# A change to a kernel

A Trainium2 kernel in raw Bass. Each change is traced through the code before it is run; then its result is given, and at the end why.

## The inputs

From the reference program:

~~~python
D_MODEL = 1024
BATCH = 1
SEQ = 512
DEPTH = 1
DEC_BATCH = 1
DEC_SEQ = 1024
PAST_LEN = 128
HEAD_DIM = 64
N_ATTN_HEADS = 8
ATTN_WIDTH = N_ATTN_HEADS * HEAD_DIM
ROT_DIM = HEAD_DIM // 4
ROPE_THETA = 500000.0
DILATED_PATTERNS = ((128, 1), (512, 4), (2048, 16))
N_SSM_HEADS = 8
SSM_HEAD_DIM = 64
SSM_WIDTH = N_SSM_HEADS * SSM_HEAD_DIM
SSM_GROUPS = 2
D_STATE = 128
CONV_K = 5
CHUNK = 128
CONV_CH = SSM_WIDTH + 2 * SSM_GROUPS * D_STATE
MIX_WIDTH = ATTN_WIDTH + SSM_WIDTH
IN_SIZES = (ATTN_WIDTH, ATTN_WIDTH, ATTN_WIDTH, SSM_WIDTH, SSM_WIDTH,
            SSM_GROUPS * D_STATE, SSM_GROUPS * D_STATE, N_SSM_HEADS, N_SSM_HEADS)
IN_WIDTH = 3 * ATTN_WIDTH + 2 * SSM_WIDTH + 2 * SSM_GROUPS * D_STATE + 2 * N_SSM_HEADS
N_EXPERTS = 16
CAPACITY_FACTOR = 2
D_FF_EXPERT = 2816
ALPHA = (2.0 * DEPTH) ** 0.25
BETA = (8.0 * DEPTH) ** -0.25
LN_EPS = 1e-5
RMS_EPS = 1e-5
kernel_name = 'hybrid_dilated_attn_ssd_ec_moe_encoder'
~~~

The reference program's inputs, by name, type and shape:

~~~text
x_prompt: float32 [1, 512, 1024]
x_sample: float32 [1, 1024, 1024]
w_in: float32 [1, 1024, 3088]
conv_w: float32 [1, 5, 1024]
conv_b: float32 [1, 1024]
dt_bias: float32 [1, 2, 8]
a_log: float32 [1, 2, 8]
d_skip: float32 [1, 8]
ssm_norm_w: float32 [1, 512]
w_out: float32 [1, 1024, 1024]
ln1_g: float32 [1, 1024]
ln1_b: float32 [1, 1024]
w_router: float32 [1, 1024, 16]
w_gate: float32 [1, 16, 1024, 2816]
w_up: float32 [1, 16, 1024, 2816]
w_down: float32 [1, 16, 2816, 1024]
ln2_g: float32 [1, 1024]
ln2_b: float32 [1, 1024]
~~~

## The kernel

This version passes the check below. Parts that the changes do not touch are left out, as marked.

~~~python
from contextlib import ExitStack
import numpy as np
import concourse.bass as bass
from concourse import mybir
F32 = mybir.dt.float32
F32R = mybir.dt.float32r
U32 = mybir.dt.uint32
ALU = mybir.AluOpType
ACT = mybir.ActivationFunctionType
P = 128
SEQS = (512, 1024)
TOK = sum(SEQS)
NT = TOK // P
FIRST_TILE = (0, SEQS[0] // P)
CLS = 4
# ... lines 16 to 18 left out
HEADS, HD = 8, 64
# ... lines 20 to 34 left out
SPAN = 512
LISTS, LIST = TOK // SPAN, 32
# ... lines 37 to 41 left out
class Mem:
# ... lines 43 to 45 left out
    def sb(self, name, shape, dt=F32):
        return self.ctx.enter_context(self.nc.sbuf_tensor(f"{self.tag}_{name}", shape, dt))
    def ps(self, name, shape, dt=F32):
        return self.ctx.enter_context(self.nc.psum_tensor(f"{self.tag}_{name}", shape, dt))
    def sem(self, name):
        sem = self.ctx.enter_context(self.nc.semaphore(f"{self.tag}_{name}"))
        self.numbers.append(sem.num)
        return sem
    def sems(self, name, n=2):
        return [self.sem(f"{name}{i}") for i in range(n)]
def by_class(of):
    return of.rearrange("p (r c) -> p c r", c=CLS)
def thirds(of):
    return of.rearrange("p (a b) -> p a b", a=CLS)
def thirds_by_class(of):
    return of.rearrange("p a (r c) -> p c a r", c=CLS)
def by_third(of):
    return of.rearrange("p c (a r) -> p c a r", a=CLS)
def first_head(res):
    n, half = TOK // CLS, D // 2
    return {"q2": res["whi"][:, 0:CLS, 0:n], "qc": res["whi"][:, CLS:, 0:n],
            "k2": res["whi"][:, 0:CLS, half:half + n + 2 * EDGE], "klo": res["whi"][:, CLS:, half:half + n + 2 * EDGE]}
# ... lines 68 to 70 left out
def stage_project(nc, dram, res):
    XB, QK, V, Z = (0, 1), (2, 3), 4, 5
    NW = 6
    SLICE = 512
    ZW = SLICE + NDT
    ZH = ZW // 2
    BANKS = 6
    RW = TOK + 4 * (CONV_K // 2)
    CW = RW - (CONV_K - 1)
    STARTS = (2, 2 + SEQS[0] + 4, 2 + SEQS[0] + 4 + 512)
    FIRST_COL = (4 * 512, 4 * 512 + 512, 0, 512, 1024, 1536)
    FIRST_PARTS = (slice(0, 1), slice(1, 2), slice(2, 4), slice(4, 6), slice(6, KD))
    FIRST_GROUPS = ((0, 0), (1, 0), (2, 0), (3, 0), (0, 1), (0, 2), (1, 1), (1, 2), (2, 1), (2, 2), (3, 1), (3, 2))
    FIRST_BANKS = (0, 1, 2, 3, 4, 5, 6, 7, 0, 1, 4, 5)
# ... lines 85 to 91 stand in the diff
    TO_END = 0
    OUT_W = 512
    OUT_PARTS = KD * D // OUT_W
    ROPE_STEPS = 6
    def width(n):
        return ZW if n == V else SLICE
    def x_high(k, toks):
        if toks.stop <= SPLIT:
            return res["whi"][:, k, toks]
        return xhi[:, k, toks.start - SPLIT:toks.stop - SPLIT]
    def x_low(k, toks):
        if toks.stop <= SPLIT:
            return res["whi"][:, k, SPLIT + toks.start:SPLIT + toks.stop]
# ... lines 105 to 113 left out
        before = [group_xb(*of) + 1 for of in order[:order.index((c, g))] if bank_xb(*of) == bank_xb(c, g)]
# ... lines 115 to 126 left out
    with ExitStack() as ctx:
        m = Mem(nc, ctx, "prj")
        xhi = m.sb("xhi", [P, KD, TOK - SPLIT], F32R)
        xlo = m.sb("xlo", [P, KD, TOK - SPLIT], F32R)
# ... lines 131 to 133 left out
        raw0 = res["early"][:, 0:2 * TOK].rearrange("p (n t) -> p n t", n=2)
# ... lines 135 to 142 left out
        head = first_head(res)
        xst = [share[:, KD * 512 * s:KD * 512 * s + KD * 512].rearrange("p (k t) -> p k t", k=KD) for s in range(2)]
        raw = [share[:, RW * s:RW * s + RW] for s in range(2)]
        acc = share[:, 2 * RW:2 * RW + CW]
        w1, w2, w3, w4 = (share[:, NT * NDT * i:NT * NDT * i + NT * NDT].rearrange("p (t n) -> p t n", t=NT) for i in range(4))
        late = KD * 512 + 1024
        vt = [share[:, late + AW * s:late + AW * s + AW] for s in range(2)]
        late += 2 * AW
        qkT = [share[:, late + 512 * s:late + 512 * s + 512].rearrange("p (i t) -> p i t", t=P) for s in range(2)]
        late += 2 * 512
        qk = [share[:, late + 512 * s:late + 512 * s + 512].rearrange("p (h e) -> p h e", e=HD) for s in range(2)]
        zt = [m.sb(f"zt{s}", [P, SLICE]) for s in range(2)]
# ... lines 155 to 161 stand in the diff
        w_first = m.sems("w_first", len(FIRST_PARTS))
        lead = m.sem("lead")
        x_in = m.sems("x_in")
        w_in = m.sems("w_in")
        x_hi = m.sem("x_hi")
        x_lo = m.sem("x_lo")
        w_hi = m.sem("w_hi")
        w_lo = m.sem("w_lo")
        w_free = m.sem("w_free")
        main_mm = m.sem("main_mm")
        evicted = m.sem("evicted")
        conv_step = m.sem("conv_step")
# ... lines 174 to 189 left out
        last_out = res["prj_last_out"]
# ... lines 191 to 201 left out
        def _(sp):
# ... lines 203 to 224 left out
                sp.dma_start(out_part(dram["wlo"], q), osl[q % 2][:].bitcast(F32)).then_inc(out_out[q % 2], 16)
                out_load(q + 2)
            for n in range(1, NW):
                for ks in halves:
                    sp.wait_ge(w_lo, KD * (n - 1) + ks.stop)
                    weights(n, ks)
                if n == V:
                    sp.dma_start(wraw[:, :, SLICE:ZW], w_src[:, :, 4 * 512 + CONV_CH:]).then_inc(w_in[V % 2], 16)
                    out_load(0)
                    out_load(1)
                    for q in range(OUT_PARTS // 2):
                        out_store(q)
# ... lines 237 to 242 stand in the diff
                for half in range(2):
                    sp.dma_start(raw0[HD * half:HD * half + HD, n, :], dram["qkT"][n * AW:n * AW + HD, :]).then_inc(raw0_in, 16)
            for s in range(2):
                sp.wait_ge(out_out[s], 32 * OUT_PARTS // 2)
            sp.wait_ge(raw0_in, 64)
            t = NT - 1
            sp.wait_ge(evicted, group_tok(Z, t) + 1)
            sp.dma_start(dram["z"][P * t:P * t + P, :], zt[t % 2][:]).then_inc(last_out, 16)
        @block.tensor
        def _(pe):
            def terms(out, hi, lo, mhi, mlo, k):
                pe.matmul(out, hi, mhi, start=(k == 0), stop=False)
# ... lines 255 to 297 left out
            def turn(j):
                if j == 0:
                    pe.wait_ge(const_in, 96)
# ... lines 301 to 303 left out
                for i in range(KD // 2):
                    mm = pe.transpose(ps[:, BANKS + j % 2, P * i:P * i + P],
                                      qk[j % 2][:, 2 * i:2 * i + 2, :].rearrange("p a e -> p (a e)"), ident[:])
                mm.then_inc(tr_mm, 1)
            def sums():
                pe.wait_ge(const_in, 96)
# ... lines 310 to 337 left out
            turn_over(pe, ps[:, m_ % BANKS, :], whi[:, 0, 0:P], xhi[:, 0, 0:512], SPARE_END)
        @block.scalar
        def _(act):
# ... lines 341 to 430 left out
            for n in range(2, NW):
                for t in range(NT):
# ... lines 433 to 445 left out
                    if n == Z and t == HEAD_KEYS:
                        act.wait_ge(raw0_in, 64)
                        act.copy(head["k2"][:, :, EDGE:EDGE + TOK // CLS], by_class(raw0[:, 1, :])).then_inc(k0_hi, 1)
# ... lines 449 to 454 left out
        def _(dve):
# ... lines 456 to 491 left out
            def steps():
# ... lines 493 to 521 left out
                keys = slice(EDGE, EDGE + TOK // CLS)
# ... lines 523 to 530 left out
                to = run_table(res)
                for d in range(2):
                    dve.tensor_copy(to[:, :, :, d, 0, :].bitcast(F32R), run[d]).then_inc(run_step, 1)
                    dve.tensor_tensor(less[d], log[d], run[d], ALU.subtract).then_inc(run_step, 1)
                for d in range(2):
                    dve.wait_ge(run_step, 2 * d + 2)
                    dve.tensor_tensor(to[:, :, :, d, 1, :].bitcast(F32R), run[d], to[:, :, :, d, 0, :], ALU.subtract).then_inc(run_step, 1)
                    dve.tensor_copy(to[:, :, :, d, 2, :].bitcast(F32R), less[d]).then_inc(run_step, 1)
                for d in range(2):
                    dve.wait_ge(run_step, 2 * d + 6)
                    dve.tensor_tensor(to[:, :, :, d, 3, :].bitcast(F32R), less[d], to[:, :, :, d, 2, :], ALU.subtract).then_inc(run_step, 1)
# ... lines 542 to 556 left out
            dve.wait_ge(const_in, 96)
# ... lines 558 to 583 left out
        def _(pool):
            pool.dma_start(cs[:], dram["rope"]).then_inc(const_in, 16)
            pool.dma_start(convw[:], dram["conv"]).then_inc(const_in, 16)
            pool.dma_start(ident[:], dram["ident"]).then_inc(const_in, 16)
            for to, name in ((tri, "tri"), (dtb, "dt_bias"), (alog, "a_log")):
                pool.dma_start(to[:], dram[name]).then_inc(const_in, 16)
# ... lines 590 to 629 left out
def stage_attend(nc, dram, res):
# ... lines 631 to 633 left out
    V_LOADS = 16 * (3 * CLS + TOK // (P * CLS))
    PAD = 64
    GRP = 512
    WIN = 2 * P
    SPARE_START, SPARE_VALUES, SPARE_END = 3, 2, 2
    AHEAD = 3
    DEEP = AHEAD + 1
    QR, KR = P // CLS, PAD // CLS
    RUN = TOK // CLS
    FULL = RUN + 2 * KR
    def variant(j):
        return 0 if j in FIRST_TILE else 2 if j + 1 in (FIRST_TILE[1], NT) else 1
    def classes(j):
        g, c = j // CLS, j % CLS
        q = (c, slice(P * g, P * g + P))
        if g == 0:
            return q, (c, slice(KR, KR + P)), 1, P
        return q, (c, slice(KR + P, KR + RUN)), 2, P if g == 1 else 0
    with ExitStack() as ctx:
        m = Mem(nc, ctx, "att")
        raw = [res["early"][:, 0:2 * TOK].rearrange("p (n t) -> p n t", n=2), m.sb("raw1", [P, 2, TOK])]
        head = first_head(res)
        q2 = [head["q2"], m.sb("q21", [P, CLS, RUN], F32R)[:]]
        qc = [head["qc"], m.sb("qc1", [P, CLS, RUN], F32R)[:]]
        k2 = [head["k2"], m.sb("k21", [P, CLS, FULL], F32R)[:]]
        klo = [head["klo"], m.sb("klo1", [P, CLS, FULL], F32R)[:]]
# ... lines 660 to 667 stand in the diff
        neg = [m.sb(f"neg{s}", [P, 2, WIN]) for s in range(DEEP)]
        probs = [m.sb(f"probs{s}", [P, 2, WIN]) for s in range(DEEP)]
        pT = [m.sb(f"pT{s}", [P, 4, P]) for s in range(2)]
        sc = [m.ps(f"sc{s}", [P, 2, WIN]) for s in range(DEEP)]
# ... lines 672 to 678 stand in the diff
        v_in = m.sems("v_in")
        pads = m.sem("pads")
        split_done = m.sem("split_done")
        score_mm = m.sem("score_mm")
        masked = m.sem("masked")
        exp_done = m.sem("exp_done")
        tr_mm = m.sem("tr_mm")
        copied = m.sems("copied")
        pv_mm = m.sem("pv_mm")
        taken = m.sem("taken")
# ... lines 689 to 695 stand in the diff
        held_sp = res["held_sp"]
        held_pool = res["held_pool"]
        held_dve = res["held_dve"]
        block = ctx.enter_context(nc.Block())
        def heads(eng, body):
            for h in range(HEADS):
                body(h, h // 2, h % 2, h == HEADS - 1)
        def queries(q, j):
            per = RUN // P
            return q[:, j // per, P * (j % per):P * (j % per) + P]
        def window(k, j):
            return k[:, :, QR * j:QR * j + 2 * QR].rearrange("p c (i r) -> p i c r", i=2)
        @block.sync
        def _(sp):
# ... lines 710 to 716 left out
            for hh in range(HEADS // 2):
                for s in range(2):
                    h = 2 * hh + s
                    if h > 1:
                        load_raw(h, s)
                    if h > 0:
                        sp.wait_ge(pv_mm, ITEMS * h + ITEMS)
                    of = dram["v"][:, h * HD:h * HD + HD]
                    if h > 0:
                        sp.sem_inc(held_sp, 1)
                    for c in range(CLS):
                        at = QR * c
                        sp.dma_start(vn[s][at:at + QR, 1:NT, :],
                                     of[PAD:TOK - PAD, :].rearrange("(t r c) e -> c r t e", c=CLS, r=QR)[c]).then_inc(v_in[s], 16)
                    if h == 0:
                        sp.wait_ge(pads, 2)
# ... lines 733 to 739 stand in the diff
                                         of[GRP * g:GRP * g + GRP, :].rearrange("(r c) e -> r c e", c=CLS)).then_inc(v_in[s], 16)
            for n in range(2):
                sp.wait_ge(rows_out[n], 16 * NT + 16 * NT - 16 * n)
            sp.wait_ge(res["prj_last_out"], 16)
            for to, name in ((res["tri"], "tri"), (res["dsk"], "d_skip"), (res["normw"], "norm_w")):
                sp.dma_start(to[:], dram[name]).then_inc(rest_in, 16)
            sp.wait_ge(split_done, SPLITS * HEADS + SPLITS)
            for t in range(2):
                sp.dma_start(xb[t], dram["xbc"].rearrange("(c p) t -> p c t", p=P)[:, :, P * t:P * t + P]).then_inc(xb_in, 16)
            last = PV0 // 2 * (HEADS - 1)
            for j in range(NT):
                g, c = j // CLS, j % CLS
                sp.wait_ge(taken, 2 + last + j + 1)
                sp.dma_start(dram["att2"][GRP * g:GRP * g + GRP, :].rearrange("(r c) f -> r c f", c=CLS)[:, c, :],
                             att[:, 1, j, :]).then_inc(comb_out, 16)
            sp.wait_ge(exp_done, DEEP + ITEMS * HEADS)
            for g in range(TOK // GRP):
                sp.dma_start(dram["ml"][GRP * g:GRP * g + GRP, :].rearrange("(r c) f -> r c f", c=CLS),
                             tab[:, 1, CLS * g:CLS * g + CLS, :]).then_inc(comb_out, 16)
            sp.wait_ge(rest_in, 48)
            sp.wait_ge(xb_in, 32)
        @block.gpsimd
        def _(pool):
            pool.sem_clear(done_sems)
            pool.sem_inc(split_done, 3 * SPLITS)
            for s in range(2):
                if s:
                    pool.wait_ge(pads, s)
                pool.memset(vn[s][:, ::NT, :], 0.0).then_inc(pads, 1)
            for n, t in enumerate((k2[1], klo[1])):
# ... lines 770 to 775 stand in the diff
                                   dram["qkT"][n * AW + HD:n * AW + 2 * HD, :]).then_inc(raw1_in, 16)
            def split(h, hh, s):
                n0 = SPLITS * h + 2 * SPLITS
                pool.wait_ge(pv_mm, ITEMS * h + ITEMS)
                if hh:
                    pool.wait_ge(qk_in[s], 64 * hh)
                else:
                    pool.wait_ge(raw1_in, 64)
                pool.wait_ge(split_done, n0)
                pool.sem_inc(held_pool, 1)
                pool.tensor_copy(q2[s], thirds(raw[s][:, 0, :])).then_inc(split_done, 1)
                pool.tensor_copy(k2[s][:, :, KR:KR + RUN], by_class(raw[s][:, 1, :])).then_inc(split_done, 1)
                pool.wait_ge(split_done, n0 + 2)
                pool.tensor_tensor(q2[s][HD:], thirds(raw[s][HD:, 0, :]), q2[s][HD:].bitcast(F32), ALU.subtract).then_inc(split_done, 1)
                pool.wait_ge(split_done, n0 + 3)
                pool.tensor_tensor(klo[s][:, :, KR:KR + RUN], by_class(raw[s][:, 1, :]), k2[s][:, :, KR:KR + RUN].bitcast(F32), ALU.subtract).then_inc(split_done, 1)
# ... lines 792 to 794 left out
            for hh in range(1, HEADS // 2):
                for s in range(2):
                    split(2 * hh + s, hh, s)
        @block.tensor
        def _(pe):
            pe.sem_inc(tr_mm, DEEP)
            pe.sem_inc(pv_mm, PV0)
            def scores(h, hh, s, j):
# ... lines 803 to 807 left out
                out = sc[b][:, 0, :].rearrange("p (i c r) -> p i c r", i=2, c=CLS)
# ... lines 809 to 811 left out
                out = sc[b][:, 1, 0:P * nb]
                pe.matmul(out, qc[s][:, cq, qs], k2[s][:, ck, ks], start=True, stop=False)
                pe.matmul(out, qc[s][:, cq, qs], klo[s][:, ck, ks], start=False, stop=True).then_inc(score_mm, 1)
            def transposes(h, j):
                n = ITEMS * h + j
                b, d = j % 2, n % DEEP
                pe.wait_ge(exp_done, DEEP + n + 1)
                pe.wait_ge(copied[b], n // 2 + 1)
                for i in range(2 + classes(j)[2]):
                    mm = pe.transpose(tr[b][:, i, :], probs[d][:, i // 2, P * (i % 2):P * (i % 2) + P], ident[:])
                mm.then_inc(tr_mm, 1)
            def values(h, hh, s, j):
                n = ITEMS * h + j
# ... lines 825 to 832 stand in the diff
                    pe.matmul(o[b][:, 0:HD], pT[b][:, i, :], vn[s][:, j + i, :], start=(i == 0), stop=(i == 1))
                nb, c = classes(j)[2], j % CLS
                for i in range(nb):
                    tile = c if nb == 1 else CLS + CLS * i + c
                    mm = pe.matmul(o[b][:, HD:2 * HD], pT[b][:, 2 + i, :], vc[s][:, tile, :], start=(i == 0), stop=(i == nb - 1))
                mm.then_inc(pv_mm, 1)
            def body(h, hh, s, last):
                for j in range(ITEMS):
                    if j + AHEAD < ITEMS:
                        scores(h, hh, s, j + AHEAD)
                    elif not last:
                        scores(h + 1, hh + s, 1 - s, j + AHEAD - ITEMS)
                    if j + 1 < ITEMS:
                        transposes(h, j + 1)
                    elif not last:
                        transposes(h + 1, 0)
                    if h == 0 and j == 0:
                        turn_over(pe, o[1][:], table[:, 0:P], table[:, 0:512], SPARE_VALUES)
                    values(h, hh, s, j)
# ... lines 852 to 858 stand in the diff
            pe.wait_ge(masked, n + 1)
            turn_over(pe, sc[n % DEEP][:].rearrange("p a b -> p (a b)"), table[:, 0:P], table[:, 0:512], SPARE_END)
        @block.vector
        def _(dve):
            dve.sem_inc(masked, DEEP)
            dve.sem_inc(copied[0], 1)
            dve.sem_inc(taken, 2)
            def mask_scores(h, j):
                n = ITEMS * h + j
                b = n % DEEP
# ... lines 869 to 875 stand in the diff
                                         ALU.add, ALU.min, tab[:, 1, j, h:h + 1]).then_inc(masked, 1)
            def copy_even(h, j):
                n = ITEMS * h + j
                if j % 2 == 0:
                    tiles = 2 + classes(j)[2]
                    dve.wait_ge(tr_mm, DEEP + n + 1)
                    dve.wait_ge(pv_mm, PV0 - 2 + n + 1)
                    dve.tensor_copy(pT[0][:, 0:tiles, :], tr[0][:, 0:tiles, :]).then_inc(copied[0], 1)
            def take(h, j):
                n = ITEMS * h + j
                dve.wait_ge(pv_mm, PV0 + n + 1)
                out = att[:, :, j, h * HD:h * HD + HD]
                dve.tensor_copy(out, o[j % 2][:, 0:2 * HD].rearrange("p (a e) -> p a e", a=2)).then_inc(taken, 1)
            def body(h, hh, s, last):
                for j in range(ITEMS):
                    if j + AHEAD < ITEMS:
                        mask_scores(h, j + AHEAD)
                    elif not last:
                        mask_scores(h + 1, j + AHEAD - ITEMS)
                    if j + 1 < ITEMS:
                        copy_even(h, j + 1)
# ... lines 897 to 903 stand in the diff
            heads(dve, body)
        @block.scalar
        def _(act):
            act.sem_inc(exp_done, DEEP)
            act.sem_inc(copied[1], 1)
            def exponent(h, j):
                n = ITEMS * h + j
                b = n % DEEP
                act.wait_ge(masked, DEEP + n + 1)
                act.wait_ge(tr_mm, n + 1)
                act.activation(probs[b][:, 0, :], neg[b][:, 0, :], ACT.Exp, bias=tab[:, 0, j, h:h + 1],
                               scale=-1.0, accum_out=tab[:, 0, j, HEADS + h:HEADS + h + 1])
                w = P * classes(j)[2]
                act.activation(probs[b][:, 1, 0:w], neg[b][:, 1, 0:w], ACT.Exp, bias=tab[:, 1, j, h:h + 1],
                               scale=-1.0, accum_out=tab[:, 1, j, HEADS + h:HEADS + h + 1]).then_inc(exp_done, 1)
            def copy_odd(h, j):
                n = ITEMS * h + j
                if j % 2:
                    tiles = 2 + classes(j)[2]
                    act.wait_ge(tr_mm, DEEP + n + 1)
                    act.wait_ge(pv_mm, PV0 - 2 + n + 1)
                    act.copy(pT[1][:, 0:tiles, :], tr[1][:, 0:tiles, :]).then_inc(copied[1], 1)
            def body(h, hh, s, last):
                for j in range(ITEMS):
                    if j + 1 < ITEMS:
                        copy_odd(h, j + 1)
                    if j + AHEAD < ITEMS:
# ... lines 931 to 942 stand in the diff
            heads(act, body)
def stage_ssd(nc, dram, res):
    GH = HEADS // GROUPS
    LT, LE, GT, GE, ONE = range(5)
    TO_END, TO_START, FROM_START, FROM_END, ALL_F, ALL_B = range(6)
    COMB = NT + TOK // 512
    MERGE = (1, 2)
    SPARE_START, SPARE_END = 3, 2
    with ExitStack() as ctx:
        m = Mem(nc, ctx, "ssd")
        tri, ident, dsk = res["tri"], res["ident"], res["dsk"]
        ex, wdt = res["ex"], res["wdt"]
        table = ex[:].rearrange("p n t h -> p (n t h)")
# ... lines 956 to 984 left out
        comb_out = res["comb_out"]
# ... lines 986 to 1040 left out
        def _(sp):
            sp.dma_start(picks[:], dram["picks"]).then_inc(picks_in, 16)
            sp.wait_ge(comb_out, 16 * COMB)
            sp.dma_start(ml, dram["ml"].rearrange("(t p) f -> p t f", p=P)).then_inc(ml_in, 16)
            at = slice(TOK - P, TOK)
# ... lines 1046 to 1058 left out
        def _(pe):
            def to_tokens(t):
# ... lines 1061 to 1063 left out
                for j in range(SSM_W // P):
                    mm = pe.transpose(psx[:, P * j:P * j + P], xb[s][:, j, :], ident[:])
                mm.then_inc(tok_mm, 1)
            def products(t):
# ... lines 1068 to 1074 left out
                for g in range(GROUPS):
                    mm = pe.transpose(psb[:, g, :], xb[s][:, SSM_W // P + g, :], ident[:])
# ... lines 1077 to 1119 left out
            for k in range(NT // 2):
                to, at = (pso, 0) if k == 0 else (psy, k - 1) if k < 5 else (psf, 0)
                mm = pe.transpose(to[:].rearrange("p h e -> p (h e)")[:, P * at:P * at + P], runs[:, k, :], ident[:])
# ... lines 1123 to 1137 left out
            turn_over(pe, seg[0][:], table[:, 0:P], table[:, 0:512], SPARE_END)
        @block.scalar
        def _(act):
# ... lines 1141 to 1176 left out
            act.copy(identr[:], ident[:]).then_inc(ident_ready, 1)
# ... lines 1178 to 1188 left out
        def _(pool):
# ... lines 1190 to 1215 left out
            pool.wait_ge(comb_out, 16 * COMB)
# ... lines 1217 to 1313 left out
def stage_mix(nc, dram, res):
# ... lines 1315 to 1327 left out
    with ExitStack() as ctx:
# ... lines 1329 to 1332 left out
        normw, ident = res["normw"], res["ident"]
# ... lines 1334 to 1352 left out
        wide = m.sb("wide", [P, SPAN // P, LISTS * LIST])
# ... lines 1354 to 1365 left out
        SPARE_START, SPARE_ROWS = 3, 2
# ... lines 1367 to 1411 left out
        SAMPLE = (LISTS - 1) * LIST
# ... lines 1413 to 1483 left out
        def _(pe):
# ... lines 1485 to 1497 left out
            def turn(i):
                if not 0 <= i < NT:
                    return
                for b, (of, done) in enumerate(((att[:, 0, tile(i), :], mix_att), (y[:, tile(i), :], mix_ssm))):
# ... lines 1502 to 1504 left out
                    for j in range(4):
                        mm = pe.transpose(tr[b][:, j, :], of[:, P * j:P * j + P], ident[:])
# ... lines 1507 to 1525 left out
            def turn_rows(i):
# ... lines 1527 to 1529 left out
                for b in range(2):
                    if i:
                        pe.wait_ge(ht_ready[b], i)
                    for j in range(4):
                        at = 512 * b + P * j
                        mm = pe.transpose(hr[b][:, j, :], normed(i)[:, at:at + P], ident[:])
# ... lines 1536 to 1548 left out
            def lists(js, n):
                pe.wait_ge(wide_ready, LISTS + n)
                for j in range(js.start, js.stop):
                    mm = pe.transpose(tr[0][0:LISTS * LIST, j, :], wide[:, j, :], ident[:])
# ... lines 1553 to 1556 left out
            for n in range(NT + 1):
                project(n, 0)
                turn(n + 1)
                if n == LISTED + 1:
                    pe.wait_ge(wide_ready, LISTS)
                    pe.wait_ge(yo_ready, len(BACK))
                    for j in range(SPAN // P):
                        mm = pe.transpose(pob[0:SAMPLE].rearrange("p h e -> p (h e)")[:, P * j:P * j + P], wide[:, j, 0:SAMPLE], ident[:])
# ... lines 1565 to 1568 left out
                if n == NT:
                    turn_over(pe, tr[1][:].rearrange("p j t -> p (j t)"), table[:, 0:P], table[:, 0:512], SPARE_ROWS)
                    pe.wait_ge(lo_ready[0], NT)
                    lists(slice(1, SPAN // P), 1)
# ... lines 1573 to 1632 left out
        def _(pool):
# ... lines 1634 to 1642 left out
            def near(i):
# ... lines 1644 to 1662 left out
            near(0)
            root_gate(0)
            add_back(1)
            near(1)
            root_gate(1)
            add_back(2)
            for n in range(NT):
                near(n + 2)
# ... lines 1671 to 1674 left out
        def _(dve):
# ... lines 1676 to 1712 left out
                if not 0 <= i < NT:
                    return
                dve.wait_ge(er_ready, i + 1)
                if i:
                    dve.wait_ge(aff_ready, i)
                dve.reciprocal(rden[:], den[:]).then_inc(aff_step, 1)
                dve.wait_ge(aff_step, i + 1)
                dve.tensor_scalar(aff[:, tile(i), :], er[:], rden[:], None, ALU.mult).then_inc(aff_ready, 1)
            per = SPAN // P
            def spread(n, tiles):
                at = slice(tiles.start % per, tiles.start % per + tiles.stop - tiles.start)
                dve.wait_ge(aff_ready, NT - tiles.start)
# ... lines 1725 to 1731 stand in the diff
                if not 0 <= i < NT:
                    return
                if i in BACK:
                    dve.wait_ge(y_added, backs(i))
                dve.wait_ge(z_in[i % 2], 16 * (i // 2) + 16)
                of = y[:, tile(i), :]
                dve.tensor_tensor(of, of, z_of(i), ALU.mult).then_inc(gated, 1)
            def norm(i):
                if not 0 <= i < NT:
                    return
                dve.wait_ge(rs_ready, i + 1)
                of = y[:, tile(i), :]
                dve.scalar_tensor_tensor(of, of, rs[:, i:i + 1], normw[:], ALU.mult, ALU.mult).then_inc(mix_ssm, 1)
            def far(i):
# ... lines 1746 to 1770 left out
            val, idx = found(res)
            gate(0)
            far(0)
# ... lines 1774 to 1779 left out
            far(1)
# ... lines 1781 to 1783 left out
            for n in range(NT + 1):
# ... lines 1785 to 1790 left out
                if n == NT:
                    at_lists(slice(1, per), 2)
                top(n - 1)
                far(n + 2)
# ... lines 1795 to 1801 left out
                if n == NT - 1:
                    spread(2, slice(1, per))
                low(n + 2, 0)
                if n == LISTED:
                    dve.wait_ge(wide_ready, 1)
                    spread(0, slice(per, 2 * per))
                    spread(1, slice(2 * per, 3 * per))
                if n == LISTED + 1:
                    dve.wait_ge(at_mm, 1)
                    dve.tensor_copy(res["affT"][0:SAMPLE], pob[0:SAMPLE].rearrange("p h e -> p (h e)")).then_inc(at_done, 1)
                    dve.wait_ge(at_done, 1)
                for r in ROUNDS_AFTER.get(n - LISTED, ()):
                    best_eight(dve, list_step, 3 * r, res["affT"][0:SAMPLE], val[0:SAMPLE, 8 * r:8 * r + 8], idx[0:SAMPLE, 8 * r:8 * r + 8])
            spread(2, slice(0, 1))
            at_lists(slice(0, 1), 3)
def stage_experts(nc, dram, res):
# ... lines 1818 to 1831 left out
    with ExitStack() as ctx:
# ... lines 1833 to 1841 left out
        part = [m.sb("part0", [P, 2, CAP]), res["found"]]
# ... lines 1843 to 1853 left out
        base = [m.sb("base_s", [NS, D]), m.sb("base_p", [NP_, D])]
# ... lines 1855 to 1857 left out
        ident = identr[:].bitcast(F32)
# ... lines 1859 to 1867 left out
        A, B, PR = 0, LIST, 2 * LIST
        val, idx = found(res)
# ... lines 1870 to 1875 left out
        const_in = m.sem("const_in")
# ... lines 1877 to 1940 left out
        def _(sp):
            sp.dma_start(flat(guv[1])[:, 0:P], dram["ident"]).then_inc(const_in, 16)
# ... lines 1943 to 2039 left out
        def _(pe):
            def fill_tokens(e, b):
                for j in range(2):
                    k = 2 * b + j
                    pe.transpose(tr[b % 2][:, j, 0:P], xg[0][:, P * k:P * k + P], ident)
                    mm = pe.transpose(tr[b % 2][:, j, P:2 * P], xg[1][:, P * k:P * k + P], ident)
# ... lines 2046 to 2097 left out
            one = ident[0:EXPERTS, 0:EXPERTS]
# ... lines 2099 to 2139 left out
        def _(act):
# ... lines 2141 to 2193 left out
                for i in range(2):
                    ps = rows_of[i]
                    act.wait_ge(fix_mean, 2 * i + 2)
                    act.activation(junk[i][0:ps], base[i][:], ACT.Square, bias=fix[0:ps, 3 * i + 2:3 * i + 3], scale=D ** -0.5,
                                   accum_out=var[0:ps, NT + i:NT + i + 1]).then_inc(fix_var, 1)
            act.wait_ge(warm_set, 1)
            act.activation(warm, warm, ACT.Silu)
            act.wait_ge(const_in, 16)
            act.copy(identr[:], flat(guv[1])[:, 0:P]).then_inc(identr_set, 1)
            steps(act, lambda n: split(0, n, 0), gate_up, down, tokens, rows, between)
            last_rows()
        @block.vector
        def _(dve):
# ... lines 2207 to 2213 stand in the diff
                dve.max(val[:, 8 * last:], work).then_inc(step, 1)
                dve.wait_ge(step, 3 * (last - ROUNDS) + 1)
                dve.max_index(idx[:, 8 * last:], val[:, 8 * last:], work).then_inc(step, 1)
                dve.wait_ge(step, 3 * (last - ROUNDS) + 2)
                dve.tensor_scalar(rowa, idx[A:A + EXPERTS, :], float(SEQS[0]), None, ALU.add).then_inc(lists_ready, 1)
                dve.tensor_copy(valb, val[B:B + EXPERTS, ::-1]).then_inc(lists_ready, 1)
                dve.tensor_scalar(rowb, idx[B:B + EXPERTS, ::-1], float(SEQS[0] + SPAN), None, ALU.add).then_inc(lists_ready, 1)
                dve.tensor_copy(valp, val[PR:PR + EXPERTS, 8 * ROUNDS:]).then_inc(lists_ready, 1)
                dve.tensor_copy(rowp, idx[PR:PR + EXPERTS, 8 * ROUNDS:]).then_inc(lists_ready, 1)
                dve.wait_ge(lists_mm, 1)
                dve.tensor_copy(res["rows"][1][:], lists[0:NP_, 5, :]).then_inc(choice, 1)
                dve.tensor_copy(grow[1][:], lists[0:NP_, 5, FIRST:FIRST + 1]).then_inc(grow_ready, 1)
                dve.tensor_copy(tok, lists[:, 0:4, :]).then_inc(choice, 1)
# ... lines 2227 to 2302 left out
                means(0)
                dve.scalar_tensor_tensor(base[1][:], flat(dnp)[0:NP_], res["gates"][1][:, LAST:], base[1][:], ALU.mult, ALU.add).then_inc(y_head, 1)
                dve.wait_ge(y_head, 1)
                dve.wait_ge(plo_ready, WIDE * LAST + 1)
                dve.scalar_tensor_tensor(base[1][:], base[1][:], 1.0, plo[:], ALU.mult, ALU.add,
                                         accum_out=fix[0:NP_, 3:4]).then_inc(y_ready, 1)
                means(1)
                for i in range(2):
                    normed(i)
            def first_split(n):
                if n == 1:
                    dve.wait_ge(gather_issued, 1)
                split(0, n, 0)
# ... lines 2316 to 2322 stand in the diff
    return {
        "whi": m.sb("whi", [P, KD, D], F32R),
        "early": m.sb("early", [P, KD * (512 + NDT)]),
        "dt": m.sb("dt", [P, NT, NDT]),
# ... lines 2327 to 2344 stand in the diff
    return ml, (fr[:, 0], fr[:, 1])
def xbc_tiles(res):
    n = NCH * P
    return [res["early"][:, n * s:n * s + n].rearrange("p (c t) -> p c t", c=NCH) for s in range(2)]
def run_table(res):
    at = 3 * D + 2 * NT * HEADS
    return res["early"][:, at:at + NT * 8 * HEADS].rearrange("p (a t d n h) -> p a t d n h", a=NT // 2, t=2, d=2, n=4)
def first_loads(res):
    at = 2 * NCH * P
    return res["early"][:, at:at + SSM_W], res["early"][:, at + SSM_W:at + 2 * SSM_W].rearrange("p (h e) -> p h e", e=HD)
def best_eight(dve, step, before, work, val, idx):
    dve.max(val, work).then_inc(step, 1)
    dve.wait_ge(step, before + 1)
    dve.max_index(idx, val, work).then_inc(step, 1)
    dve.wait_ge(step, before + 2)
    dve.match_replace(work, val, work, -1.0).then_inc(step, 1)
    dve.wait_ge(step, before + 3)
def residents_later(nc, ctx):
    m = Mem(nc, ctx, "res")
    att = m.sb("att", [P, 2, NT, AW])
    return {
        "att": att,
# ... lines 2367 to 2373 stand in the diff
def residents_state(nc, ctx):
    m = Mem(nc, ctx, "res")
    return {
        "stb": m.sb("stb", [P, NT, HEADS, HD]),
    }
def layouts(x_prompt, x_sample, w_in, conv_w, conv_b, dt_bias, a_log, d_skip, ssm_norm_w, w_out,
            ln1_g, ln1_b, w_router, w_gate, w_up, w_down, ln2_g, ln2_b):
    a = {}
    x = np.concatenate([np.asarray(x_prompt)[0], np.asarray(x_sample)[0]], axis=0)
    a["x"] = np.ascontiguousarray(x)
    a["xT"] = np.ascontiguousarray(x.T)
    a["w_in"] = np.asarray(w_in)[0]
    taps = np.concatenate([np.asarray(conv_w)[0], np.asarray(conv_b)[0][None]], axis=0)
# ... lines 2387 to 2407 left out
    near = np.abs(col - P // 2 - r) <= P // 2
    kinds = (near & (col >= P // 2), near, near & (col < P + P // 2))
    turn = np.arange(P).reshape(P // CLS, CLS).T.reshape(-1)
    bands = np.stack([np.where(k, 0.0, NEG) for k in kinds], axis=1).astype(np.float32)
    a["band"] = np.ascontiguousarray(bands[:, :, np.concatenate([turn, P + turn])])
    step = np.arange(3 * P)[None, :] - P - r
    times = (np.abs(step) <= P // 2).astype(np.float64) + (step % 4 == 0)
    a["comb"] = np.where(times > 0, np.log(np.maximum(times, 1)), NEG).astype(np.float32)
    i = np.arange(P)
    lt, le = i[:, None] < i[None, :], i[:, None] <= i[None, :]
    a["tri"] = np.ascontiguousarray(np.stack([lt, le, lt.T, le.T, lt | lt.T | le], axis=1).astype(np.float32))
    a["ident"] = np.eye(P, dtype=np.float32)
    sums = i[:, None] // (2 * HEADS) % 2 == 0
    own = [i[:, None] // (4 * HEADS) == v for v in range(4)]
    parts = [i[:, None] % HEADS == np.arange(HEADS)[None, :], sums, ~sums]
    for v in own:
        parts += [v & ~sums, v & sums]
    a["picks"] = np.concatenate(parts, axis=1).astype(np.float32)
    return a
def build(nc, dram):
    with ExitStack() as ctx:
# ... lines 2429 to 2437 stand in the diff
            stage_mix(nc, dram, res)
        stage_experts(nc, dram, router)
def kernel(**inputs):
    import concourse.bacc as bacc
    from concourse.bass_utils import run_bass_kernel_spmd
    nc = bacc.Bacc("TRN2", target_bir_lowering=False, num_devices=1)
    arrays = layouts(**inputs)
    dram = {name: nc.dram_tensor(f"in_{name}", a.shape, mybir.dt.from_np(a.dtype), kind="ExternalInput").ap()
            for name, a in arrays.items()}
    scratch = {"v": [TOK, AW], "qkT": [2 * AW, TOK], "xbc": [CONV_CH, TOK], "h": [TOK, D], "acc": [TOK, D],
               "att2": [TOK, AW], "ml": [TOK, 2 * HEADS], "whi": [D, D], "wlo": [D, D], "z": [TOK, SSM_W]}
    for name, shape in scratch.items():
        dram[name] = nc.dram_tensor(f"tmp_{name}", shape, F32, kind="Internal").ap()
    dram["out"] = nc.dram_tensor("out", [TOK, D], F32, kind="ExternalOutput").ap()
# ... lines 2452 to 2455 left out
~~~

## The check

Each version is built for the chip and then run in the instruction-level simulator with its race detector on. The run must end, and the outputs must be finite and agree with the reference within bounds. A version can fail by a data race, a semaphore race, a deadlock, NaN or inf, wrong values, a read of memory that it has not written, or a refusal by the build. The simulator fills memory that was never written with NaN and refuses most reads of bytes that still belong to an earlier tile.

## Change 1, to the kernel above

~~~diff
--- before.py
+++ after.py
@@ -85,7 +85,7 @@
     LEAD = 13
     LOG_TERMS = 9
     TINY = 1.0e-38
-    SPARE_END = 12
+    SPARE_END = 6
     HEAD_KEYS, HEAD_TURNED = 4, 8
     SPLIT = 512
     LT, LE, GT, GE, ONE = range(5)
@@ -155,7 +155,7 @@
         convw = m.sb("convw", [P, NCH, CONV_K + 1])
         rope = m.sb("rope", [P, 4, HEADS, HALF_ROT])
         cs = m.sb("cs", [P, NT, 2, HALF_ROT])
-        ident = m.sb("ident", [P, P])
+        ident = res["ident"]
         ps = m.ps("ps", [P, 8, 512])
         const_in = res["prj_const_in"]
         x_first = m.sems("x_first", len(FIRST_PARTS))
@@ -237,6 +237,10 @@
             for q in range(OUT_PARTS // 2, OUT_PARTS):
                 out_store(q)
             sp.wait_ge(w_lo, KD * NW)
+            near, far = mask_tables(res)
+            for v in range(3):
+                sp.dma_start(near[v], dram["band"][:, v, :]).then_inc(res["mask_in"], 16)
+            sp.dma_start(far, dram["comb"]).then_inc(res["mask_in"], 16)
             for s in range(2):
                 sp.wait_ge(rows_out[s], 16 * NT + 16)
             for n in range(2):
@@ -660,8 +664,7 @@
         vn = [m.sb(f"vn{s}", [P, NT + 1, HD]) for s in range(2)]
         vc = [m.sb(f"vc{s}", [P, NT, HD]) for s in range(2)]
         warm = m.sb("warm", [P, 1])
-        band = m.sb("band", [P, 3, WIN])
-        comb = m.sb("comb", [P, 3 * P])
+        band, comb = mask_tables(res)
         ident = res["ident"]
         xb = xbc_tiles(res)
         table = res["ex"][:].rearrange("p n t h -> p (n t h)")
@@ -672,7 +675,6 @@
         tr = [m.ps(f"tr{s}", [P, 4, P]) for s in range(2)]
         o = [m.ps(f"o{s}", [P, 512]) for s in range(2)]
         att, tab = res["att"], res["tab"]
-        const_in = m.sem("const_in")
         rest_in = m.sem("rest_in")
         raw1_in = res["raw1_in"]
         qk_in = m.sems("qk_in")
@@ -689,7 +691,8 @@
         comb_out = res["comb_out"]
         rows_out = [res[f"prj_rows_out{s}"] for s in range(2)]
         xb_in = m.sem("xb_in")
-        v0_in = m.sem("v0_in")
+        v0_in = res["v0_in"]
+        v0_end = m.sem("v0_end")
         done_sems = res["done_sems"]
         res["done_sems"] = range(min(m.numbers), max(m.numbers) + 1)
         assert len(res["done_sems"]) == len(m.numbers)
@@ -733,7 +736,10 @@
                     for c in range(CLS):
                         at = QR * c
                         sp.dma_start(vn[s][at + KR:at + QR, 0, :], of[0:PAD, :].rearrange("(r c) e -> c r e", c=CLS)[c]).then_inc(v_in[s], 16)
-                        sp.dma_start(vn[s][at:at + KR, NT, :], of[TOK - PAD:, :].rearrange("(r c) e -> c r e", c=CLS)[c]).then_inc(v_in[s], 16)
+                    for c in range(CLS):
+                        at = QR * c
+                        sp.dma_start(vn[s][at:at + KR, NT, :],
+                                     of[TOK - PAD:, :].rearrange("(r c) e -> c r e", c=CLS)[c]).then_inc(v_in[s] if h else v0_end, 16)
                     if h > 0:
                         for g in range(TOK // GRP):
                             sp.dma_start(vc[s][:, CLS * g:CLS * g + CLS, :],
@@ -770,6 +776,9 @@
                 pool.wait_ge(pads, 2 + n)
                 gaps = t[:].rearrange("p c (a b) -> p c a b", b=KR)[:, :, ::FULL // KR - 1, :]
                 pool.memset(gaps.bitcast(F32), 0.0).then_inc(pads, 1)
+            for g in range(TOK // GRP):
+                pool.dma_start(vc[0][:, CLS * g:CLS * g + CLS, :],
+                               dram["v"][GRP * g:GRP * g + GRP, 0:HD].rearrange("(r c) e -> r c e", c=CLS)).then_inc(v0_in, 16)
             for n in range(2):
                 for half in range(2):
                     pool.dma_start(raw[1][HD * half:HD * half + HD, n, :],
@@ -825,8 +834,10 @@
                 b = j % 2
                 if h == 0 and j == 0:
                     pe.wait_ge(v0_in, 16 * (TOK // GRP))
+                if h == 0 and j == NT - 1:
+                    pe.wait_ge(v0_end, 16 * CLS)
                 if j == 0:
-                    pe.wait_ge(v_in[s], V_LOADS * (hh + 1) - 16 * (TOK // GRP) * (s == 0))
+                    pe.wait_ge(v_in[s], V_LOADS * (hh + 1) - 16 * (TOK // GRP + CLS) * (s == 0))
                 pe.wait_ge(copied[b], n // 2 + 2)
                 pe.wait_ge(taken, n + 1)
                 for i in range(2):
@@ -852,7 +863,6 @@
             for j in range(AHEAD):
                 scores(0, 0, 0, j)
             turn_over(pe, o[0][:], table[:, 0:P], table[:, 0:512], SPARE_START)
-            pe.wait_ge(const_in, 48)
             transposes(0, 0)
             heads(pe, body)
             n = ITEMS * HEADS
@@ -869,7 +879,7 @@
                 dve.wait_ge(score_mm, n + 1)
                 dve.wait_ge(exp_done, n + 1)
                 dve.sem_inc(held_dve, 1)
-                dve.tensor_tensor_reduce(neg[b][:, 0, :], sc[b][:, 0, :], band[:, variant(j), :], -1.0, 3.0e38,
+                dve.tensor_tensor_reduce(neg[b][:, 0, :], sc[b][:, 0, :], band[variant(j)], -1.0, 3.0e38,
                                          ALU.add, ALU.min, tab[:, 0, j, h:h + 1])
                 _, _, nb, at = classes(j)
                 dve.tensor_tensor_reduce(neg[b][:, 1, 0:P * nb], sc[b][:, 1, 0:P * nb], comb[:, at:at + P * nb], -1.0, 3.0e38,
@@ -897,7 +907,7 @@
                     elif not last:
                         copy_even(h + 1, 0)
                     take(h, j)
-            dve.wait_ge(const_in, 48)
+            dve.wait_ge(res["mask_in"], 64)
             for j in range(AHEAD):
                 mask_scores(0, j)
             copy_even(0, 0)
@@ -931,12 +941,6 @@
                         exponent(h, j + AHEAD)
                     elif not last:
                         exponent(h + 1, j + AHEAD - ITEMS)
-            act.dma_start(band[:], dram["band"]).then_inc(const_in, 16)
-            act.dma_start(comb[:], dram["comb"]).then_inc(const_in, 16)
-            act.dma_start(ident[:], dram["ident"]).then_inc(const_in, 16)
-            for g in range(TOK // GRP):
-                act.dma_start(vc[0][:, CLS * g:CLS * g + CLS, :],
-                              dram["v"][GRP * g:GRP * g + GRP, 0:HD].rearrange("(r c) e -> r c e", c=CLS)).then_inc(v0_in, 16)
             act.activation(warm[:], res["dt"][:, 0, 0:1], ACT.Exp)
             for j in range(AHEAD):
                 exponent(0, j)
@@ -1725,7 +1729,7 @@
                 dve.tensor_copy(wide[:, at, LIST * n:LIST * n + EXPERTS], aff[:, tiles, :]).then_inc(wide_ready, 1)
             def at_lists(js, n):
                 dve.wait_ge(at_mm, n)
-                to = res["affT"][SAMPLE:].rearrange("e (j t) -> e j t", j=per)
+                to = res["affT"][SAMPLE:LISTS * LIST].rearrange("e (j t) -> e j t", j=per)
                 dve.tensor_copy(to[:, js, :], tr[0][SAMPLE:LISTS * LIST, js, :]).then_inc(at_done, 1)
                 dve.wait_ge(at_done, n)
             def gate(i):
@@ -2207,7 +2211,7 @@
             for sem, n in ((lo_done, BUFS), (summed, 2)):
                 dve.sem_inc(sem, n)
             def choose():
-                work = res["affT"][:]
+                work = res["affT"][0:LISTS * LIST]
                 last = NS // 8 - 1
                 for n in range(ROUNDS, last):
                     best_eight(dve, step, 3 * (n - ROUNDS), work, val[:, 8 * n:8 * n + 8], idx[:, 8 * n:8 * n + 8])
@@ -2316,7 +2320,7 @@
             steps(dve, first_split, gate_up, down, tokens, rows, between)
             last_rows()
 def residents_held(nc, ctx):
-    names = [f"held_{e}" for e in ("sp", "act", "dve", "pool", "pe")] + ["prj_const_in", "prj_xbc_out0", "prj_xbc_out1", "prj_rows_out0", "prj_rows_out1", "comb_out", "raw1_in", "prj_last_out"]
+    names = [f"held_{e}" for e in ("sp", "act", "dve", "pool", "pe")] + ["prj_const_in", "prj_xbc_out0", "prj_xbc_out1", "prj_rows_out0", "prj_rows_out1", "comb_out", "raw1_in", "prj_last_out", "mask_in", "v0_in"]
     return {name: ctx.enter_context(nc.semaphore(name)) for name in names}
 def residents_first(nc, ctx):
     m = Mem(nc, ctx, "res")
@@ -2327,18 +2331,23 @@
         "dtA": m.sb("dtA", [P, NT, NDT]),
         "ex": m.sb("ex", [P, 6, NT, HEADS]),
         "wdt": m.sb("wdt", [P, 2, NT, HEADS]),
+        "ident": m.sb("ident", [P, P]),
+        "band2": m.sb("band2", [P, 2 * P]),
     }
 def residents_router(nc, ctx):
     m = Mem(nc, ctx, "rtr")
     return {
         "gates": [m.sb("gates_s", [CAPS[1], EXPERTS]), m.sb("gates_p", [CAPS[0], EXPERTS])],
         "rows": [m.sb("rows_s", [CAPS[1], EXPERTS], U32), m.sb("rows_p", [CAPS[0], EXPERTS], U32)],
-        "affT": m.sb("affT", [LISTS * LIST, SPAN]),
+        "affT": m.sb("affT", [P, SPAN]),
         "found": m.sb("found", [P, 2, CAP]),
     }
 def found(res):
     flat = res["found"][0:LISTS * LIST].rearrange("p a b -> p (a b)")
     return flat[:, 0:CAPS[1]], flat[:, CAPS[1]:2 * CAPS[1]].bitcast(U32)
+def mask_tables(res):
+    near = [res["affT"][:, 0:2 * P], res["affT"][:, 2 * P:4 * P], res["band2"][:]]
+    return near, res["found"][:].rearrange("p a b -> p (a b)")
 def merge_parts(res):
     ml = res["found"][:, 0].rearrange("p (t f) -> p t f", t=NT)
     fr = res["found"][:, 1].rearrange("p (i t h) -> p i t h", i=2, t=NT)
@@ -2367,7 +2376,6 @@
         "y": att[:, 1],
         "tab": m.sb("tab", [P, 2, NT, 2 * HEADS]),
         "tri": m.sb("tri", [P, 5, P]),
-        "ident": m.sb("ident", [P, P]),
         "dsk": m.sb("dsk", [P, HEADS]),
         "normw": m.sb("normw", [P, SSM_W]),
     }
@@ -2429,9 +2437,9 @@
         held = residents_held(nc, ctx)
         router = dict(residents_router(nc, ctx), **held)
         with ExitStack() as mixer:
-            res = dict(residents_first(nc, mixer), **held)
+            res = dict(residents_first(nc, mixer), **router)
             stage_project(nc, dram, res)
-            res.update(residents_later(nc, mixer), **router)
+            res.update(residents_later(nc, mixer))
             stage_attend(nc, dram, res)
             res.update(residents_state(nc, mixer))
             stage_ssd(nc, dram, res)
~~~

### Trace

1. The hunks, in order.
- Project `SPARE_END` goes from 12 to 6.
- Project `ident` becomes `res["ident"]`.
- Project SP gains four DMAs into `mask_tables(res)`, on `mask_in`.
- Attend `band, comb` become views of `affT`, `band2` and `found`. Attend `const_in` goes.
- `v0_in` becomes a held semaphore, and a local `v0_end` is added.
- The `vn` tile NT loads get their own loop and, for h = 0, `v0_end`.
- The `vc[0]` loads move from the scalar queue to the gpsimd queue.
- PE gains a `v0_end` wait, changes its `v_in` constant and loses its `const_in` wait. DVE waits `mask_in` 64.
- `affT` grows to 128 partitions, and two users are sliced to 96.
- `ident` and `band2` go into the first residents, `ident` leaves the later ones, and `router` is passed before the project stage.

2. `SPARE_END`. The printed call is `turn_over(pe, ps[:, m_ % BANKS, :], whi[:, 0, 0:P], xhi[:, 0, 0:512], SPARE_END)`. Its body is left out. The argument is a repeat count over operands that do not change, and no printed wait counts those repeats. Nothing printed depends on 12.

3. Do the mask views fit? CAP is 1536·2/16 = 192, consistent with CAPS of 64 and 128, so `found` is [128, 2, 192]. Flattened it gives 384 columns, equal to `comb` [128, 3·128]. `affT` is [128, 512], giving two views of 256, and `band2` is 256. `dram["band"]` is stacked on axis 1 into [128, 3, 256], so `dram["band"][:, v, :]` is [128, 256]. All four DMAs match in shape and dtype. The old `affT` had only 96 partitions, which is why it had to become `[P, SPAN]`.

4. Are the names there when project runs? `res = dict(residents_first(nc, mixer), **router)`, and `router` includes `held`, so `affT`, `found` and `mask_in` exist. `residents_later` no longer returns `ident`, so the update leaves the loaded one in place.

5. Are the mask bytes ready before the first read? SP issues 4 DMAs at +16 each, 64 in all, and DVE runs `dve.wait_ge(res["mask_in"], 64)` before `mask_scores(0, 0)`. The DMA engines page says that only the full count proves landing, and 64 is the whole total, so no partial mixture of four transfers can meet it. `mask_in` is held, so it lies outside the range that attend's `pool.sem_clear(done_sems)` clears. No earlier printed access touches `affT` or `found`.

6. Are the masks overwritten while still being read? `merge_parts` places `ml` over `found`. The ssd SP loads it after `sp.wait_ge(comb_out, 16 * COMB)`, with COMB = 12 + 3 = 15. Attend issues 12 `att2` DMAs and 3 `ml` DMAs, and the last three follow `sp.wait_ge(exp_done, DEEP + ITEMS * HEADS)`. Every exponent waits `masked`, incremented by the second reduce, which is the one that reads `comb`. So every `comb` read precedes that load. The `fr` writers are left out; the printed Pool wait in ssd is on the same 240. The first printed `affT` writes come in mix, on DVE, after `at_mm` and long after the last `band` read.

7. `ident`. Pool loads it in project on `const_in`: `cs`, `convw`, `ident`, `tri`, `dtb` and `alog` make 6·16 = 96. PE waits 96 in `turn(0)` and in `sums`. Attend PE comes later in the same stream, so removing `pe.wait_ge(const_in, 48)` leaves `transposes(0, 0)` covered. The ssd `act.copy(identr[:], ident[:])` follows ACT waits on `tr_mm`, which is raised after PE saw the 96. Did the old 48 protect anything else? It also covered band and comb, for DVE, now under `mask_in`.

8. Counts on `v_in`. V_LOADS = 16·(12 + 3) = 240. For h = 0, `v_in[0]` receives 4 main and 4 tile-0 DMAs, 128; the wait is 240 − 16·(3 + 4) = 128. For h = 2 the full 240 arrives, total 368; the wait is 480 − 112 = 368. For h = 6 the total is 128 + 720 = 848 and the wait is 960 − 112 = 848. For s = 1 nothing is subtracted: h = 1 waits 240, h = 7 waits 960. Every wait equals all the increments issued so far. Can h = 2 increments leak into the 128? SP first waits `pv_mm` at 12·2 + 12 = 36. With PV0 = 24 (PV0 // 2·7 being the 84 items before the last head) that means twelve value steps done, after PE passed its 128. They cannot.

9. `v0_end`. Four DMAs give 64, and PE waits 16·CLS = 64 at h = 0, j = 11. `vn[s][:, j + i, :]` first reaches tile 12 at j = 11, i = 1; j = 10 stops at tile 11. The pad memset of tiles 0 and 12 is ordered by `sp.wait_ge(pads, 2)` before these loads. The h = 2 rewrite of tile 12 follows `pv_mm` 36, which needs j = 11 and so `v0_end`.

10. `vc[0]` from Pool. Three DMAs give 48, and PE waits 16·3. Source and destination are both F32, [128, 4, 64], so the gpsimd queue takes them. They sit after the pad memsets and wait on none of PE's results, so no cycle forms. What orders them after the writes of `dram["v"]`? The issuer changes from ACT to Pool. Attend's Pool already reads `dram["qkT"]` at this point with no printed wait in front. Whether every engine is joined at the end of a `Block` is not printed; Pool's opening clear of `done_sems` is sound only if it is.

11. Do shifted addresses meet a store still in flight? The last Z stores read `zt`, and attend waits for them late. Relative to the end of the first residents, `zt` follows `xhi` and `xlo` (65,536 bytes), left-out buffers and `share` (at least 32,768). Attend's new blocks, with later residents, total about 126.5 KB and are about 5 KB shorter than before. Earlier attend addresses move down and the region's end recedes from `zt`. The exact `zt` offset is left out, so this remains a modest doubt.

12. Space: project grows by `band2`, 1,024 bytes; `ident` merely moves. Attend loses 4,608 and gains 1,024. Mix and ssd grow by 1,024. The total cannot be formed. The `done_sems` contiguity assertion sees one local fewer and two held more, which is no evident break.

13. `affT` users: `res["affT"][SAMPLE:LISTS * LIST]` is rows 64 to 95, matching `tr[0][SAMPLE:LISTS * LIST]`. `work` is 96 rows, matching `val`. Other printed uses already slice `0:SAMPLE`. Stale mask rows 96 to 127 are not consumed.

14. Weighing: no fault follows from the printed lines. The riskiest new access is DVE reading masks from `affT` and `found`, closed in front by `mask_in` 64 and behind by `exp_done` to `comb_out`. Residual risks are the `dram["v"]` read from Pool and buffer reuse at the stage border. The forecast is a pass.

Verdict before the run: it passes the check (chance of passing: 82 in 100).

### Result

The version passed the check.

## Why change 1 passed

A near version was refused by the build:

~~~text
AssertionError: ran out of SBUF while allocating tensor prj_zt1 (dt.float32[128, 512]); need 2048B, have 480B (base=228864, top=229344)
  line 2455, in kernel: build(nc, dram)
  line 2436, in build: stage_project(nc, dram, res)
  line 154, in stage_project: zt = [m.sb(f"zt{s}", [P, SLICE]) for s in range(2)]
  line 47, in sb: return self.ctx.enter_context(self.nc.sbuf_tensor(f"{self.tag}_{name}", shape, dt))
~~~

From that version to this one (the hunks that bear on the fault; 6 others are left out):

~~~diff
--- before.py
+++ after.py
@@ -238,6 +238,8 @@
                 out_store(q)
             sp.wait_ge(w_lo, KD * NW)
-            for name in ("band", "comb"):
-                sp.dma_start(res[name][:], dram[name]).then_inc(res["mask_in"], 16)
+            near, far = mask_tables(res)
+            for v in range(3):
+                sp.dma_start(near[v], dram["band"][:, v, :]).then_inc(res["mask_in"], 16)
+            sp.dma_start(far, dram["comb"]).then_inc(res["mask_in"], 16)
             for s in range(2):
                 sp.wait_ge(rows_out[s], 16 * NT + 16)
@@ -663,5 +665,6 @@
         vc = [m.sb(f"vc{s}", [P, NT, HD]) for s in range(2)]
         warm = m.sb("warm", [P, 1])
-        band, comb, ident = res["band"], res["comb"], res["ident"]
+        band, comb = mask_tables(res)
+        ident = res["ident"]
         xb = xbc_tiles(res)
         table = res["ex"][:].rearrange("p n t h -> p (n t h)")
@@ -2329,7 +2332,6 @@
         "ex": m.sb("ex", [P, 6, NT, HEADS]),
         "wdt": m.sb("wdt", [P, 2, NT, HEADS]),
-        "band": m.sb("band", [P, 3, 2 * P]),
-        "comb": m.sb("comb", [P, 3 * P]),
         "ident": m.sb("ident", [P, P]),
+        "band2": m.sb("band2", [P, 2 * P]),
     }
 def residents_router(nc, ctx):
@@ -2338,5 +2340,5 @@
         "gates": [m.sb("gates_s", [CAPS[1], EXPERTS]), m.sb("gates_p", [CAPS[0], EXPERTS])],
         "rows": [m.sb("rows_s", [CAPS[1], EXPERTS], U32), m.sb("rows_p", [CAPS[0], EXPERTS], U32)],
-        "affT": m.sb("affT", [LISTS * LIST, SPAN]),
+        "affT": m.sb("affT", [P, SPAN]),
         "found": m.sb("found", [P, 2, CAP]),
     }
@@ -2344,4 +2346,7 @@
     flat = res["found"][0:LISTS * LIST].rearrange("p a b -> p (a b)")
     return flat[:, 0:CAPS[1]], flat[:, CAPS[1]:2 * CAPS[1]].bitcast(U32)
+def mask_tables(res):
+    near = [res["affT"][:, 0:2 * P], res["affT"][:, 2 * P:4 * P], res["band2"][:]]
+    return near, res["found"][:].rearrange("p a b -> p (a b)")
 def merge_parts(res):
     ml = res["found"][:, 0].rearrange("p (t f) -> p t f", t=NT)
@@ -2433,7 +2438,7 @@
         router = dict(residents_router(nc, ctx), **held)
         with ExitStack() as mixer:
-            res = dict(residents_first(nc, mixer), **held)
+            res = dict(residents_first(nc, mixer), **router)
             stage_project(nc, dram, res)
-            res.update(residents_later(nc, mixer), **router)
+            res.update(residents_later(nc, mixer))
             stage_attend(nc, dram, res)
             res.update(residents_state(nc, mixer))
~~~

The tightest point is SBUF during `stage_project`. The near version put `band` (3·256·4 = 3,072 bytes) and `comb` (384·4 = 1,536 bytes) into `residents_first`, which stay allocated while project runs. The message shows 480 bytes left where `zt1` needs 2,048, so it was short by 1,568.

This version keeps only `"band2": m.sb("band2", [P, 2 * P])`, 1,024 bytes, which frees 3,584. `zt1` then leaves 480 + 3,584 − 2,048 = 2,016. The allocations printed after it are `convw` (8·6·4 = 192), `rope` (4·8·8·4 = 1,024) and `cs` (12·2·8·4 = 768), 1,984 together. About 32 bytes remain, taking `NCH` as 8 and `HALF_ROT` as 8 from the reference sizes.

The other masks go to `affT` and `found`, which are allocated before project in any case. Making `affT` `[P, SPAN]` costs nothing, since the allocator reserves its 2,048 bytes on all partitions.

Sharing is safe because the printed later uses come after the last mask read. The `ml` load waits `comb_out` for 16·15 = 240, whose last three increments follow `exp_done`. DVE's first mask read waits `mask_in` 64, four full DMAs. The deciding rule is the allocator's limit, given by the message.

On a chip. No chip run of this version is shown, and a pass in the simulator leaves that open.

The trace in hindsight. Steps 5 and 6 closed the sharing of `affT` and `found`, the main new hazard. Steps 8 and 9 hold as well: 128, 368, 848 and 960 match what has been issued, and tile 12 is first read at j = 11.

The tightest risk was left open: step 12 says "The total cannot be formed", and its growth of 1,024 bytes is right, but that growth uses nearly all the room. The near message later allows the sum.

Steps 2, 11 and 12 rested on left-out lines: the body of `turn_over`, the offset of `zt`, and the project total; step 10 rested on the join at the end of a `Block`, which is not printed. The pass settles in the simulator the `dram["v"]` read from Pool and the stage-border reuse, and in the build the space.

To carry over. When tables are moved into an earlier stage so that they load ahead, count that stage's SBUF bytes as well. Where the tables borrow buffers that are idle until later, check that a wait puts their last read before the owner's first write.
